# A change to a kernel

A Trainium2 kernel in raw Bass. Each change is traced through the code before it is run; then its result is given, and at the end why.

## The inputs

From the reference program:

~~~python
D_MODEL = 1024
BATCH = 1
SEQ = 1024
DEPTH = 2
GRID_W = 64
CTX_LEN = 256
RMS_EPS = 1e-6
DN_HEADS = 4
DN_DK = 128
DN_DV = 128
DN_CHUNK = 64
QKV_CONV = 3
SC_WIDTH = 512
SC_CONV = 3
DN_QK_W = DN_HEADS * DN_DK
DN_V_W = DN_HEADS * DN_DV
QKV_W = 2 * DN_QK_W + DN_V_W
C_GATE = QKV_W
C_ALPHA = C_GATE + DN_V_W
C_BETA = C_ALPHA + 2 * DN_HEADS
C_SC = C_BETA + 2 * DN_HEADS
IN0_COLS = C_SC + 3 * SC_WIDTH
MIX0_WIDTH = DN_V_W + SC_WIDTH
ATT_HEADS = 16
ATT_KV_HEADS = 4
GQA_GROUP = ATT_HEADS // ATT_KV_HEADS
ATT_HD = 64
WINDOW = 128
Q_BLOCK = 128
ROPE_BASE = 10000.0
IN1_COLS = (ATT_HEADS + 2 * ATT_KV_HEADS) * ATT_HD
MIX1_WIDTH = ATT_HEADS * ATT_HD
N_GROUPS = 4
EXPERTS_PER_GROUP = 8
N_EXPERTS = N_GROUPS * EXPERTS_PER_GROUP
TOP_K = 2
D_EXPERT = 512
MOE_BLOCK = 128
N_EVEN = (DEPTH + 1) // 2
N_ODD = DEPTH // 2
kernel_name = 'hybrid_deltanet_shortconv_swa_hmoe_prefix_dit'
F32 = jnp.float32
_drawn_inputs = setup_inputs
def setup_inputs(seed: int = 0) -> dict:
    key = jax.random.key(seed)
    ks = jax.random.split(key, 24)
    D = D_MODEL
    def nrm(k, shape, fan):
        return jax.random.normal(k, shape, F32) * (fan ** -0.5)
    def std(k, shape):
        return jax.random.normal(k, shape, F32)
    dt = jnp.exp(jax.random.uniform(ks[13], (N_EVEN, 2, DN_HEADS), F32,
                                    minval=math.log(1e-3), maxval=math.log(1e-1)))
    return {
        'x': std(ks[0], (BATCH, SEQ, D)),
        'c': std(ks[1], (BATCH, D)),
        'ctx': std(ks[2], (BATCH, CTX_LEN, D)),
        'c_ctx': std(ks[3], (D,)),
        'ada_w': nrm(ks[4], (DEPTH, D, 6 * D), D),
        'ada_b': 0.02 * std(ks[5], (DEPTH, 6 * D)),
        'norm_mix': 1.0 + 0.1 * std(ks[6], (DEPTH, D)),
        'norm_ffn': 1.0 + 0.1 * std(ks[7], (DEPTH, D)),
        'norm_final': 1.0 + 0.1 * std(ks[8], (D,)),
        'ab_w_in': nrm(ks[9], (N_EVEN, D, IN0_COLS), D),
        'ab_conv_qkv': nrm(ks[10], (N_EVEN, QKV_CONV, QKV_W), QKV_CONV),
        'ab_conv_sc': nrm(ks[11], (N_EVEN, SC_CONV, SC_WIDTH), SC_CONV),
        'ab_a_log': jnp.log(jax.random.uniform(ks[12], (N_EVEN, 2, DN_HEADS), F32, minval=1.0, maxval=16.0)),
        'ab_dt_bias': dt + jnp.log(-jnp.expm1(-dt)),
        'ab_out_norm': 1.0 + 0.1 * std(ks[14], (N_EVEN, DN_DV)),
        'ab_w_out': nrm(ks[15], (N_EVEN, MIX0_WIDTH, D), MIX0_WIDTH),
        'at_w_in': nrm(ks[16], (N_ODD, D, IN1_COLS), D),
        'at_sink': 0.5 * std(ks[17], (N_ODD, ATT_HEADS)),
        'at_w_out': nrm(ks[18], (N_ODD, MIX1_WIDTH, D), MIX1_WIDTH),
        'moe_w_group': nrm(ks[19], (DEPTH, D, N_GROUPS), D),
        'moe_w_expert': nrm(ks[20], (DEPTH, D, N_EXPERTS), D),
        'moe_w1': nrm(ks[21], (DEPTH, N_EXPERTS, D, D_EXPERT), D),
        'moe_w3': nrm(ks[22], (DEPTH, N_EXPERTS, D, D_EXPERT), D),
        'moe_w2': nrm(ks[23], (DEPTH, N_EXPERTS, D_EXPERT, D), D_EXPERT),
    }
def setup_inputs(seed=0):
    import zlib
    import numpy as np
    out = dict(_drawn_inputs(seed))
    spreads = {}
    factors = {'at_sink': 8.0}
    for name, (base, spread) in spreads.items():
        noise = np.random.default_rng([zlib.crc32(name.encode()), seed]).standard_normal(out[name].shape)
        drawn = base * np.exp(spread * noise) if base else spread * noise
        out[name] = jnp.asarray(drawn.astype(out[name].dtype))
    for name, factor in factors.items():
        out[name] = (out[name] * factor).astype(out[name].dtype)
    return out
~~~

## The kernel

This version passes the check below. Parts that the changes do not touch are left out, as marked.

~~~python
from contextlib import ExitStack, contextmanager
import numpy as np
import concourse.bass as bass
import concourse.mybir as mybir
F32 = mybir.dt.float32
I32 = mybir.dt.int32
U32 = mybir.dt.uint32
ACT = mybir.ActivationFunctionType
ALU = mybir.AluOpType
AX = mybir.AxisListType
P = 128
D = 1024
KC = D // P
SEQ, CTX = 1024, 256
# ... lines 15 to 19 left out
NH = 4
W0 = NH * P
ATT_H, ATT_KV, HD = 16, 4, 64
# ... lines 23 to 30 left out
UNIT = P // 2
# ... lines 32 to 35 left out
def primed(n):
    return n + PRIME
# ... lines 38 to 41 left out
    def __init__(self, eng, sem, per=0):
        self.eng, self.sem, self.per, self.base, self.n = eng, sem, per, 0, 0
# ... lines 44 to 64 left out
    def sb(self, name, shape, dt=F32):
        self.ids += 1
        return self.scopes[-1].enter_context(self.nc.sbuf_tensor(f"{name}_{self.ids}", list(shape), dt))
    def sem(self, name, start=PRIME):
        self.ids += 1
        sem = self.nc.alloc_semaphore(f"{name}_{self.ids}")
        self.sems[-1].append(sem)
        if start:
            self.unprimed.append(sem)
        return sem
    def block(self):
        for sem in self.unprimed:
# ... lines 77 to 90 left out
def ds(i, n):
    return bass.ds(i, n)
def modulation(k, l, block=None, banks_free=None):
# ... lines 94 to 119 left out
    if l == 0:
        @block.gpsimd
        def _(pool):
            pool.dma_start(k.eye[:], dr["const_eye"]).then_inc(h_in, 16)
# ... lines 124 to 130 left out
    def _(pe):
        pe.wait_ge(c_silu, 1)
        for g in range(GR):
# ... lines 134 to 137 left out
            for j in range(KC):
                pe.wait_ge(w_in[j], (g + 1) * 16)
                for q in RQ:
                    mm = pe.matmul(bank(g, q)[32 * q:32 * q + 2, :], sc[:, j, :],
                                   w[:, j, q * NW:(q + 1) * NW], start=(j == 0), stop=(j == KC - 1))
                mm.then_inc(piece_used, 1)
# ... lines 144 to 174 left out
def spread_row(k, eng, dst, l, v, m, done):
    row = k.dram["mods"][l, v:v + 1, m * D:(m + 1) * D]
    eng.dma_start(dst, row.to_broadcast([P, D])).then_inc(done, 16)
def norm_mod(k, l, which, first, aT=None, logits=None, early=None):
# ... lines 179 to 181 left out
    S = k.sb("shift_rows", [P, 2, D])
# ... lines 183 to 191 left out
    NL = GROUPS + NE
# ... lines 193 to 203 left out
    def _(sp):
# ... lines 205 to 209 left out
        if moe:
# ... lines 211 to 214 left out
            def body(i, n, v):
                for u in range(2):
                    sp.wait_ge(a_ready, primed(2 * n + u + 1))
                    sp.dma_start(dr["moe_x"][ds(i * 2 * P + u * P, P), :], a[u][:]).then_inc(a_stored[u], 16)
# ... lines 219 to 222 left out
    def _(act):
# ... lines 224 to 229 left out
        def body(i, n, v):
            for u in range(2):
# ... lines 232 to 234 left out
                for half in range(2):
# ... lines 236 to 240 left out
                    nc.scalar.copy(dst, src).then_inc(aT_ready, 1)
# ... lines 242 to 277 left out
    def _(pe):
# ... lines 279 to 281 left out
        def body(i, n, v):
# ... lines 283 to 289 left out
            if moe:
                pe.wait_ge(logits_taken, primed(2 * n))
                for u in range(2):
                    pe.wait_ge(aT_ready, primed(4 * n + 2 * u + 2))
                    for c in range(KC):
                        mm = pe.matmul(k.bank[4 + u][:, 0:NL], fT[:, u, c, :], wr[:, c, :],
                                       start=(c == 0), stop=(c == KC - 1))
                    mm.then_inc(logits_ready, 1)
        passes(pe, body)
def project0(k, aT):
# ... lines 300 to 312 left out
    ones, zero = k.sb("ones", [P, P]), k.sb("zero", [P, D])
# ... lines 314 to 318 left out
    consts_in, ones_set, pads_set = k.sem("consts_in"), k.sem("ones_set"), k.sem("pads_set")
# ... lines 320 to 336 left out
    def _(sp):
# ... lines 338 to 347 left out
        with sp.Fori(1, NH) as h:
            for j in range(PARTS):
                sp.wait_ge(z_ready[j % 2], primed((h - 1) * CNT[j % 2] + use(j) + 1))
                sp.dma_start(w[j][:], src[:, :, ds(h * P + COLS[j], P)]).then_inc(w_in[j], 16)
    def store_channels(eng, part, h):
# ... lines 353 to 355 left out
        eng.dma_start(out[CT:NT, :, ds(h * P, P)].rearrange("t p n -> p t n"),
                      z[:, LAT0:LAT0 + SEQ].rearrange("p (t n) -> p t n", n=P)).then_inc(y_stored, 16)
    @block.gpsimd
    def _(pool):
        nc.gpsimd.memset(ones[:], 1.0).then_inc(ones_set, 1)
# ... lines 361 to 363 left out
        pool.dma_start(more, zero[:].unsqueeze(1).to_broadcast([P, MAXP - 2 * NT, D])).then_inc(cleared, 16)
        with pool.Fori(0, NH) as h:
# ... lines 366 to 368 left out
            for n, part in enumerate((2, 3)):
                pool.wait_ge(turn_taken, primed(h * 6 + 3 * n + 3))
                pool.dma_start(dr["heads"][part, :, :, ds(h * P, P)].rearrange("t p n -> p t n"),
# ... lines 372 to 378 left out
    def _(pe):
        pe.wait_ge(wab_in, primed(16))
        pe.wait_ge(ones_set, primed(1))
        for t in range(NT):
            for j in range(KC):
                mm = pe.matmul(k.bank[7][:, t * 4 * NH:(t + 1) * 4 * NH], aT[:, j, t * P:(t + 1) * P], wab[:, j, :],
                               start=(j == 0), stop=(j == KC - 1))
        mm.then_inc(ab_ready, 1)
        pe.wait_ge(ab_taken, primed(1))
        def part(h, j):
# ... lines 389 to 392 left out
            for n, (at, width) in enumerate(SPANS):
                for c in range(KC):
                    mm = pe.matmul(k.bank[3 * s + n][:, 0:width], w[j][:, c, :], aT[:, c, at:at + width],
                                   start=(c == 0), stop=(c == KC - 1))
            mm.then_inc(z_ready[s], 1)
# ... lines 398 to 401 left out
        def norms(h, n):
            pe.wait_ge(sq_ready, primed(h * 2 + n + 1))
            for s, (at, width) in enumerate(SPANS):
                at += 2 if s else 0
                pe.matmul(aux(h, 3 * n + s)[:, 0:width], ones[:], y[:, at:at + width],
                          start=True, stop=True).then_inc(norm_ready, 1)
        def turns(h, n):
# ... lines 409 to 412 left out
            for g in range(3):
                to = aux(h, 6 + 3 * n + g)
                for q in range(min(4, NT - 4 * g)):
                    t = 4 * g + q
                    at = t * P + (2 if t >= CT else 0)
                    mm = pe.transpose(to[:, q * P:(q + 1) * P], z[:, at:at + P], k.eye[:])
                mm.then_inc(norm_ready, 1)
# ... lines 420 to 432 left out
    def _(act):
        act.wait_ge(ab_ready, primed(1))
        nc.scalar.copy(k.ab[:].rearrange("p t n -> p (t n)"), k.bank[7][:, 0:NT * 4 * NH]).then_inc(ab_taken, 1)
        act.wait_ge(pads_set, primed(1))
        def raw(h, j, dst):
            s = j % 2
            act.wait_ge(z_ready[s], primed(h * CNT[s] + use(j) + 1))
            for n, (at, width) in enumerate(SPANS):
                at += 3 if n else 1
                c = nc.scalar.copy(dst[:, at:at + width], k.bank[3 * s + n][:, 0:width])
# ... lines 443 to 453 left out
        def take_turns(h, n):
            act.wait_ge(bt_free, primed(h * 2 + n))
            for g in range(3):
                act.wait_ge(norm_ready, primed(h * AUX + 6 + 3 * n + g + 1))
                tiles = min(4, NT - 4 * g)
                nc.scalar.copy(bt[:, 4 * g:4 * g + tiles, :].rearrange("p t n -> p (t n)"),
                               k.bank[6 + g % 2 if n == 0 else 7 - g % 2][:, 0:tiles * P]).then_inc(turn_taken, 1)
        with act.Fori(0, NH) as h:
# ... lines 462 to 472 left out
            for m, (at, width) in enumerate(SPANS):
                c = nc.scalar.activation(k.gate[:, ds(h, 1), at:at + width].rearrange("p a n -> p (a n)"),
# ... lines 475 to 482 left out
    def _(dve):
# ... lines 484 to 489 left out
        def conv(h, taps, col):
            c = taps[:, :, ds(h + col, 1)].rearrange("p t a -> p (t a)")
# ... lines 492 to 510 left out
        with dve.Fori(0, NH) as h:
# ... lines 512 to 532 left out
            for n, (at, width) in enumerate(SPANS):
                c = nc.vector.tensor_tensor(k.short[:, ds(h, 1), at:at + width].rearrange("p a n -> p (a n)"),
# ... lines 535 to 538 left out
def delta_scan(k, oT):
    nc, dr = k.nc, k.dram
    R2 = range(2)
    merge = k.sb("merge", [P, 2, LEVELS, P])
    ones = k.sb("ones", [P, P])
# ... lines 544 to 552 left out
    KT, QT, K, V = per_step("KT"), per_step("QT"), per_step("K"), per_dir("V")
# ... lines 554 to 557 left out
    VB, R, VN, VD, S = per_dir("V_beta"), per_dir("R"), per_dir("v_new"), per_dir("v_decayed"), per_dir("S")
    consts_in, ones_set, state_set, stats = k.sem("consts_in"), k.sem("ones_set"), k.sem("state_set"), k.sem("stats")
# ... lines 560 to 564 left out
    g_rows, kk_ready, a_turned, p_ready, dt_ready = (sems(n) for n in ("g_rows", "kk_ready", "a_turned", "p_ready", "dt_ready"))
    ks_ready, vn_ready, o_ready, ds_ready = (sems(n) for n in ("ks_ready", "vn_ready", "o_ready", "ds_ready"))
    e_ready, at_ready, kq_ready, t_ready, pm_ready = (sems(n) for n in ("e_ready", "at_ready", "kq_ready", "t_ready", "pm_ready"))
    tt_ready, r_ready, vd_ready, o_added, s_ready = (sems(n) for n in ("tt_ready", "r_ready", "vd_ready", "o_added", "s_ready"))
# ... lines 569 to 572 left out
    bank = [[k.bank[4 * d + n][:].rearrange("p (h n) -> p h n", h=NH) for n in range(4)] for d in R2]
# ... lines 574 to 583 left out
    def stat(x, t, d):
        return (x[:, ds(t, 1), NH * d:NH * d + NH].rearrange("p a h -> p (a h)").unsqueeze(2)
                .to_broadcast([P, NH, P]))
    def all_heads(x):
        return x.unsqueeze(1).to_broadcast([P, NH, P])
# ... lines 589 to 591 left out
    def _(sp):
        sp.dma_start(merge[:], dr["const_merge"].rearrange("d l p n -> p d l n")).then_inc(consts_in, 16)
        sp.dma_start(alog[:], dr["ab_a_log"].rearrange("a d h -> a (d h)").to_broadcast([P, 2 * NH])).then_inc(consts_in, 16)
        sp.dma_start(dtb[:], dr["ab_dt_bias"].rearrange("a d h -> a (d h)").to_broadcast([P, 2 * NH])).then_inc(consts_in, 16)
        def body(s, i, u, tiles):
            for d in R2:
# ... lines 598 to 600 left out
                for part, dst in enumerate((QT, KT, K)):
                    sp.dma_start(dst[d][u][:].rearrange("p h n -> p (h n)"),
                                 dr["heads"][part, ds(tiles[d], 1)].rearrange("a p n -> p (a n)")).then_inc(tile_in[d][u], 16)
            for d in R2:
                sp.wait_ge(vb_ready[d], primed(s))
                sp.dma_start(V[d][:].rearrange("p h n -> p (h n)"),
                             dr["heads"][3, ds(tiles[d], 1)].rearrange("a p n -> p (a n)")).then_inc(v_in[d], 16)
        passes(sp, body)
    @block.gpsimd
    def _(pool):
        nc.gpsimd.memset(ones[:], 1.0).then_inc(ones_set, 1)
# ... lines 612 to 615 left out
        def body(s, i, u, tiles):
            for d in R2:
                pool.wait_ge(g_rows[d], primed(s))
                nc.gpsimd.tensor_tensor(GU[d][:], all_heads(k.tri[:, d, :]), stat(la, tiles[d], d), ALU.mult).then_inc(rows_in[d], 1)
                nc.gpsimd.tensor_tensor(BI[d][:], all_heads(k.eye[:]), stat(beta, tiles[d], d), ALU.mult).then_inc(rows_in[d], 1)
# ... lines 621 to 624 left out
            for d in R2:
# ... lines 626 to 629 left out
                nc.gpsimd.tensor_tensor(TT[d][:], all_heads(k.eye[:]), TT[d][:], ALU.subtract).then_inc(tt0_ready[d], 1)
            for d in R2:
# ... lines 632 to 634 left out
                pool.wait_ge(r_ready[d], primed(s))
                pool.wait_ge(o_ready[d], primed(s))
                nc.gpsimd.tensor_tensor(QTd[d][:], QT[d][u][:], EG[d][:], ALU.mult).then_inc(qtd_ready[d], 1)
                nc.gpsimd.tensor_tensor(VB[d][:], V[d][:], stat(beta, tiles[d], d), ALU.mult).then_inc(vb_ready[d], 1)
            for d in R2:
                pool.wait_ge(o_ready[d], primed(s + 1))
# ... lines 641 to 643 left out
    def _(act):
# ... lines 645 to 657 left out
        def body(s, i, u, tiles):
# ... lines 659 to 665 left out
            for d in R2:
                act.wait_ge(vn_ready[d], primed(s + 1))
                act.wait_ge(o_ready[d], primed(s))
                nc.scalar.copy(VN[d][:], bank[d][1]).then_inc(vn_copied[d], 1)
        passes(act, body)
    @block.vector
    def _(dve):
        dve.wait_ge(consts_in, primed(48))
        prep = Steps(dve, prep_order)
        bias = dtb[:].unsqueeze(1).to_broadcast(ST)
# ... lines 676 to 679 left out
        prep.link(nc.vector.scalar_tensor_tensor(out=la[:], in0=la[:], scalar=-1.0,
                                                 in1=alog[:].unsqueeze(1).to_broadcast(ST), op0=ALU.mult, op1=ALU.mult))
# ... lines 682 to 694 left out
        def body(s, i, u, tiles):
# ... lines 696 to 709 left out
            for d in R2:
                dve.wait_ge(a_turned[d], primed(s + 1))
                st.link(nc.vector.tensor_tensor(T[d][:], bank[d][0], all_heads(merge[:, d, 0, :]), ALU.mult))
                nc.vector.tensor_tensor(T[d][:], all_heads(k.eye[:]), T[d][:], ALU.subtract).then_inc(t_ready[d], 1)
            for n in range(MERGES):
                for d in R2:
                    dve.wait_ge(p_ready[d], primed(s * MERGES + n + 1))
# ... lines 717 to 730 left out
            for d in R2:
# ... lines 732 to 734 left out
                nc.vector.tensor_tensor(R[d][:], VB[d][:], R[d][:], ALU.subtract).then_inc(r_ready[d], 1)
# ... lines 736 to 738 left out
            for d in R2:
                o = oT[:, :, ds(tiles[d] * P, P)]
                dve.wait_ge(o_ready[d], primed(s + 1))
# ... lines 742 to 749 left out
    def _(pe):
        pe.wait_ge(ones_set, primed(1))
# ... lines 752 to 754 left out
        pe.matmul(flat[0][2][:, 0:2 * NT * NH], ones[:], la[:].rearrange("p t h -> p (t h)"),
# ... lines 756 to 758 left out
        def heads(to, lhs, rhs, start=True, stop=True):
            for h in range(NH):
                mm = pe.matmul(to[:, h, :], lhs[:, h, :], rhs[:, h, :], start=start, stop=stop)
            return mm
        def body(s, i, u, tiles):
            for d in R2:
                pe.wait_ge(rows_in[d], primed(2 * s + 2))
                pe.wait_ge(r_ready[d], primed(s))
                pe.wait_ge(vd_ready[d], primed(s))
                pe.wait_ge(vn_copied[d], primed(s))
                pe.matmul(flat[d][0][:], ones[:], GU[d][:].rearrange("p h n -> p (h n)"), start=True, stop=True)
                pe.matmul(flat[d][1][:], ones[:], BI[d][:].rearrange("p h n -> p (h n)"), start=True,
# ... lines 771 to 777 left out
            for d in R2:
                pe.wait_ge(at_ready[d], primed(s + 1))
                pe.wait_ge(eg_ready[d], primed(s + 1))
                for h in range(NH):
                    mm = pe.transpose(bank[d][0][:, h, :], AT[d][:, h, :], k.eye[:])
                mm.then_inc(a_turned[d], 1)
            for n in range(MERGES):
                for d in R2:
# ... lines 786 to 789 left out
                    heads(bank[d][1], AT[d], T[d]).then_inc(p_ready[d], 1)
# ... lines 791 to 801 left out
            for d in R2:
                pe.wait_ge(r_ready[d], primed(s + 1))
                pe.wait_ge(tt_ready[d], primed((s + 1) * MERGES))
                heads(bank[d][1], TT[d], R[d]).then_inc(vn_ready[d], 1)
            for d in R2:
                pe.wait_ge(vn_copied[d], primed(s + 1))
                pe.wait_ge(qtd_ready[d], primed(s + 1))
                for h in range(NH):
                    pe.matmul(bank[d][2][:, h, :], S[d][:, h, :], QTd[d][:, h, :], start=True, stop=False)
                    mm = pe.matmul(bank[d][2][:, h, :], VN[d][:, h, :], KQ[d][:, h, :], start=False, stop=True)
                mm.then_inc(o_ready[d], 1)
# ... lines 813 to 816 left out
def gate_heads(k, oT, early):
    nc, dr = k.nc, k.dram
    ones, wn = k.sb("ones", [P, P]), k.sb("out_norm", [P, 1])
    sq, r = k.sb("squares", [P, 3, 512]), k.sb("rstd", [P, 3, 512])
    w_in, ones_set, sq_ready, sum_ready = k.sem("w_in"), k.sem("ones_set"), k.sem("sq_ready"), k.sem("sum_ready")
# ... lines 822 to 824 left out
    def span(x, h, at, width):
        return x[:, ds(h, 1), at:at + width].rearrange("p a n -> p (a n)")
# ... lines 827 to 831 left out
    def _(pool):
        nc.gpsimd.memset(ones[:], 1.0).then_inc(ones_set, 1)
# ... lines 834 to 848 left out
    def _(pe):
        pe.wait_ge(ones_set, primed(1))
        with pe.Fori(0, NH) as h:
            for n, (at, width) in enumerate(SPANS):
                pe.wait_ge(sq_ready, primed(h * 3 + n + 1))
                pe.wait_ge(mean_ready, primed(h * 3))
                pe.matmul(k.bank[n][:, 0:width], ones[:], sq[:, n, 0:width], start=True, stop=True).then_inc(sum_ready, 1)
# ... lines 856 to 873 left out
def project_out(k, l, first, lhs, weights):
# ... lines 875 to 885 left out
    def _(pe):
        pe.wait_ge(w_in, primed(weights.all_in))
        for n, t in enumerate(tiles):
            if n >= 2:
                pe.wait_ge(y_scaled, primed(2 * n - 2))
            for half in range(2):
                for c in range(KC):
                    mm = pe.matmul(k.bank[2 * (n % 2) + half][:], lhs(c, t), w[:, c, half * 512:(half + 1) * 512],
                                   start=(c == 0), stop=(c == KC - 1))
                mm.then_inc(y_ready, 1)
# ... lines 896 to 919 left out
def route(k, first, logits, slots, wts, table):
# ... lines 921 to 924 left out
    ones, strict = k.sb("ones", [P, P]), k.sb("strict", [P, P])
# ... lines 926 to 952 left out
    def _(sp):
        sp.dma_start(ramp[:], dr["const_ramp"].to_broadcast([P, P])).then_inc(c_in, 16)
    @block.gpsimd
    def _(pool):
        nc.gpsimd.memset(ones[:], 1.0).then_inc(consts, 1)
        nc.gpsimd.tensor_tensor(strict[:], k.tri[:, 0, :], k.eye[:], ALU.subtract).then_inc(consts, 1)
# ... lines 959 to 976 left out
    def _(pe):
# ... lines 978 to 981 left out
        pe.matmul(k.bank[1][:, 0:T * NE], ones[:], flat, start=True, stop=True).then_inc(counted, 1)
    @block.vector
    def _(dve):
        V = nc.vector
        st = Steps(dve, order)
        G, E = logits[:, :, 0:GROUPS], logits[:, :, GROUPS:].rearrange("p t (g e) -> p t g e", g=GROUPS)
        def cols(x, n):
            return x.unsqueeze(2).to_broadcast([P, T, n])
        def rows(x, n):
            return x[:, 0:n].unsqueeze(1).to_broadcast([P, T, n])
# ... lines 992 to 1002 left out
        st.link(V.tensor_tensor(big[:], E, gh[:].unsqueeze(3).to_broadcast([P, T, GROUPS, PER]), ALU.mult))
# ... lines 1004 to 1012 left out
        for c in range(2):
            st.link(V.tensor_tensor(hot[:, c].rearrange("p t (g e) -> p t g e", g=GROUPS),
                                    gh[:].unsqueeze(3).to_broadcast([P, T, GROUPS, PER]),
                                    eh[:, c].unsqueeze(2).to_broadcast([P, T, GROUPS, PER]), ALU.mult))
# ... lines 1017 to 1031 left out
        st.link(V.tensor_tensor(over[:], run[:].unsqueeze(2).to_broadcast([P, NE, MOST]),
                                thresholds[:].unsqueeze(1).to_broadcast([P, NE, MOST]), ALU.is_gt))
        st.link(V.tensor_reduce(units[:], over[:], AX.X, ALU.add))
        st.link(V.tensor_tensor_scan(incl[:], ones[:, 0:NE], units[:], 0.0, ALU.mult, ALU.add))
        st.link(V.tensor_tensor(excl[:], incl[:], units[:], ALU.subtract))
        st.link(V.tensor_scalar(excl[:], excl[:], float(UNIT), None, ALU.mult))
        st.link(V.tensor_tensor(pos[:], pos[:], excl[:].unsqueeze(1).to_broadcast([P, T, NE]), ALU.add))
# ... lines 1039 to 1044 left out
        st.link(V.tensor_tensor_scan(rank_upto[:], ones[:, 0:NE], active[:], 0.0, ALU.mult, ALU.add))
        st.link(V.tensor_tensor(rank[:], rank_upto[:], active[:], ALU.subtract))
        R = slice(0, NE)
        by_rank = ramp[:, R].unsqueeze(2).to_broadcast([P, NE, NE])
        st.link(V.tensor_tensor(cmp[:, R], rank_upto[:].unsqueeze(1).to_broadcast([P, NE, NE]), by_rank, ALU.is_le))
# ... lines 1050 to 1052 left out
        st.link(V.tensor_tensor(cmp[:, R], rank[:].unsqueeze(1).to_broadcast([P, NE, NE]), by_rank, ALU.is_le))
        st.link(V.tensor_tensor(cmp[:, R], cmp[:, R], units[:].unsqueeze(1).to_broadcast([P, NE, NE]), ALU.mult))
        st.link(V.tensor_reduce(last_unit[:], cmp[:, R], AX.X, ALU.add))
        st.link(V.tensor_scalar(thresholds2[:], ramp[:, 0:MAXP], 2.0, None, ALU.mult))
        st.link(V.tensor_tensor(blocks_of[:], last_unit[:].unsqueeze(2).to_broadcast([P, NE, MAXP]),
                                thresholds2[:].unsqueeze(1).to_broadcast([P, NE, MAXP]), ALU.is_gt))
# ... lines 1059 to 1064 left out
        st.link(V.tensor_tensor(cmp[:], far[:].unsqueeze(1).to_broadcast([P, U, NE]),
                                ramp[:, 0:U].unsqueeze(2).to_broadcast([P, U, NE]), ALU.is_le))
# ... lines 1067 to 1071 left out
        for r in range(RING):
            if r:
                st.link(V.tensor_scalar(triple[:], triple[:], 1.0, None, ALU.add))
            st.link(V.tensor_tensor(cmp[:, :, 0:NR], owner[:].unsqueeze(2).to_broadcast([P, U, NR]),
                                    triple[:].unsqueeze(1).to_broadcast([P, U, NR]), ALU.is_ge))
            st.link(V.tensor_reduce(rounds[:, r], cmp[:, :, 0:NR], AX.X, ALU.add))
        per = tf[:, Table.OF_BLOCK:].rearrange("p (b n) -> p b n", n=Table.PER)
        st.link(V.scalar_tensor_tensor(out=owner[:], in0=rounds[:, 0], scalar=-float(RING), in1=owner[:], op0=ALU.mult, op1=ALU.add))
# ... lines 1080 to 1083 left out
        st.link(V.tensor_tensor(cmp[:, 0:B], tf[:, Table.BLOCKS_UPTO:Table.BLOCKS_UPTO + NE].unsqueeze(1).to_broadcast([P, B, NE]),
                                ramp[:, 0:B].unsqueeze(2).to_broadcast([P, B, NE]), ALU.is_le))
# ... lines 1086 to 1090 left out
        for u in range(2):
# ... lines 1092 to 1094 left out
            st.link(V.tensor_tensor(cmp[:, 0:B, 0:NR], nxt[:].unsqueeze(2).to_broadcast([P, B, NR]),
                                    triple[:].unsqueeze(1).to_broadcast([P, B, NR]), ALU.is_ge))
# ... lines 1097 to 1102 left out
def experts(k, l, first, table):
    nc, dr = k.nc, k.dram
    R2, RR = range(2), range(RING)
# ... lines 1106 to 1128 left out
    def _(sp):
        def entry(base, m, lo, hi):
            return sp.value_load(table[0:1, ds(m + base, 1)], min_val=lo, max_val=hi)
        def load13(m, r, wait=True):
            e = entry(Table.EXPERT, m, 0, NE - 1)
            used = entry(Table.BLOCKS_UPTO, m - RING, 1, MAXP) if wait else None
            for half, name in enumerate(("moe_w1", "moe_w3")):
                if wait:
                    sp.wait_ge((xw1_ready, up_ready)[half], primed(used))
                sp.dma_start(w13[:, r, half, :], dr[name][l, ds(e, 1)].rearrange("a (p j) n -> p (a j n)", p=P)).then_inc(w13_in[r], 16)
        active = sp.value_load(table[0:1, Table.ACTIVE:Table.ACTIVE + 1], min_val=1, max_val=NE)
        sp.wait_ge(idx_in, 16)
        load13(0, 0, wait=False)
# ... lines 1142 to 1150 left out
    def _(pool):
# ... lines 1152 to 1154 left out
        def gather(j):
            if not isinstance(j, int) or j:
                pool.wait_ge(x_in, j * 16)
            nc.gpsimd.tensor_copy(one[:], idx[:, ds(j, 1)]).then_inc(idx_ready, 1)
# ... lines 1159 to 1167 left out
    X, UP, HT, Y = (0, 1), (2, 3), 4, (5, 6)
    @block.tensor
    def _(pe):
        def entry(j, n, hi):
            return pe.value_load(table[0:1, ds(j * Table.PER + (Table.OF_BLOCK + n), 1)], min_val=0, max_val=hi)
# ... lines 1173 to 1176 left out
        def turn_x(j):
# ... lines 1178 to 1181 left out
            for c in range(KC):
                t = pe.transpose(k.bank[X[c // 4]][:, (c % 4) * P:(c % 4 + 1) * P], x[:, c:D:KC], k.eye[:])
            t.then_inc(x_turned, 1)
        def turn_h(j):
            pe.wait_ge(h_ready, primed(j + 1))
            for c in range(FC):
                t = pe.transpose(k.bank[HT][:, c * P:(c + 1) * P], h[:, c:FF:FC], k.eye[:])
# ... lines 1189 to 1191 left out
        def up(j, buf, loads):
# ... lines 1193 to 1196 left out
            def products(r):
                for half in R2:
                    for c in range(KC):
                        for u in R2:
                            mm = pe.matmul(k.bank[UP[half]][u * UNIT:(u + 1) * UNIT, :], xT[:, c, u * UNIT:(u + 1) * UNIT],
                                           w13[:, r if u else ds(buf[0], 1), half, c * FF:(c + 1) * FF].rearrange(
                                               "p n -> p n" if u else "p a n -> p (a n)"),
                                           start=(c == 0), stop=(c == KC - 1))
                    mm.then_inc((xw1_ready, up_ready)[half], 1)
            by_buffer(buf[1], products)
        def down(j):
# ... lines 1208 to 1213 left out
            def products(r):
                for half in R2:
                    for c in range(FC):
                        for u in R2:
                            at = c * D + half * 512
                            mm = pe.matmul(k.bank[Y[half]][u * UNIT:(u + 1) * UNIT, :], hT[:, c, u * UNIT:(u + 1) * UNIT],
                                           w2[:, r if u else ds(buf[0], 1), at:at + 512].rearrange(
                                               "p n -> p n" if u else "p a n -> p (a n)"),
                                           start=(c == 0), stop=(c == FC - 1))
                    mm.then_inc((y0_mm, y_mm)[half], 1)
# ... lines 1224 to 1239 left out
    def _(act):
# ... lines 1241 to 1246 left out
        def turned(j):
# ... lines 1248 to 1250 left out
            nc.scalar.copy(*copy_xT(0)).then_inc(xT_act, 1)
        def second(j):
            act.wait_ge(y_mm, primed(j + 1))
            act.wait_ge(y_stored, primed(j * 16))
            nc.scalar.copy(y[:, 512:], k.bank[Y[1]][:]).then_inc(y_act, 1)
            act.wait_ge(y_act, primed(j + 1))
            act.wait_ge(y_dve, primed(j + 1))
            act.dma_start(dr["moe_y"][ds(j * P, P), :], y[:]).then_inc(y_stored, 16)
        def value(column, lo, hi):
            return act.value_load(table[0:1, ds(column, 1)], min_val=lo, max_val=hi)
        def load2(rank, r):
            e = value(rank + Table.EXPERT, 0, NE - 1)
            act.dma_start(w2[:, r, :], dr["moe_w2"][l, ds(e, 1)].rearrange("a (p j) n -> p (a j n)", p=P)).then_inc(w2_in[r], 16)
# ... lines 1264 to 1316 left out
def combine(k, l, first, slots, wts, final=False):
    nc, dr, H = k.nc, k.dram, k.H
    R2 = range(2)
# ... lines 1320 to 1331 left out
    def _(sp):
        for v in R2:
            spread_row(k, sp, g[:, v, :], l, v, 5, g_in)
        if final:
            sp.dma_start(w[:], dr["norm_final"].rearrange("(a n) -> a n", a=1).to_broadcast([P, D])).then_inc(w_in, 16)
# ... lines 1337 to 1407 left out
def project1(k, aT, weights):
    nc, dr = k.nc, k.dram
    R2 = range(2)
    QW, KW = ATT_H * HD, ATT_KV * HD
    RH = (QW + KW) // HD
    NF = HD // 4
# ... lines 1414 to 1416 left out
    kd = [k.sb(f"k_twice{s}", [P, ATT_KV, 2, HD]) for s in R2]
# ... lines 1418 to 1450 left out
    def _(pe):
        pe.wait_ge(w_in, primed(weights.all_in))
        def project(t):
# ... lines 1454 to 1456 left out
            for g in ((2,) if t < CT else (0, 1, 2)):
                for c in range(KC):
                    mm = pe.matmul(k.bank[3 * s + g][:], aT[:, c, t * P:(t + 1) * P], w[:, c, g * 512:(g + 1) * 512],
                                   start=(c == 0), stop=(c == KC - 1))
            mm.then_inc(z_ready, 1)
        def turn(t):
            s = t % 2
            pe.wait_ge(kd_ready, primed(t + 1))
            for g in ((2,) if t < CT else (0, 1, 2)):
# ... lines 1466 to 1468 left out
                for q in range(4):
# ... lines 1470 to 1472 left out
                    mm = pe.transpose(k.bank[6 + r % 2][:, q * P:(q + 1) * P], src, k.eye[:])
                mm.then_inc(turned, 1)
# ... lines 1475 to 1480 left out
    def _(act):
        for t in range(NT + 1):
            if t < NT:
# ... lines 1484 to 1487 left out
                for g in ((2,) if t < CT else (0, 1, 2)):
                    c = nc.scalar.copy(z[s][:, g * 512:(g + 1) * 512], k.bank[3 * s + g][:])
# ... lines 1490 to 1499 left out
                nc.scalar.copy(kd[s][:], keys.unsqueeze(2).to_broadcast([P, ATT_KV, 2, HD])).then_inc(kd_ready, 1)
            if t > 0:
                u = t - 1
                for g in ((2,) if u < CT else (0, 1, 2)):
                    r = rounds(u) + (g if u >= CT else 0)
                    act.wait_ge(turned, primed(r + 1))
                    nc.scalar.copy(out[u % 2][:, 4 * g:4 * g + 4, :].rearrange("p c n -> p (c n)"),
                                   k.bank[6 + r % 2][:]).then_inc(taken, 1)
    def halves(t):
        s = t % 2
        u = z[s][:, 0:QW + KW].rearrange("p (h a b f) -> p h a b f", a=2, b=2, f=NF)
        cos, sin = (rope[:, t - CT, n].unsqueeze(1).to_broadcast([P, RH, 2, NF]) for n in R2)
# ... lines 1512 to 1535 left out
def attend(k, att, early):
    nc, dr = k.nc, k.dram
    R2 = range(2)
    W, C = 3 * P, CTX
    PAIRS, KVS = ATT_H // 2, ATT_KV
    M, KM = 2 * PAIRS, 2 * KVS
    PASSES = LT // 2
    SCALE = HD ** -0.5
    q, kw = [k.sb(f"q{u}", [P, PAIRS, P]) for u in R2], [k.sb(f"k_win{u}", [P, 3, KVS, P]) for u in R2]
    vw, band = [k.sb(f"v_win{u}", [P, 3, KVS * HD]) for u in R2], [k.sb(f"band{u}", [P, W]) for u in R2]
    kc, vc = k.sb("k_ctx", [P, KVS, C]), k.sb("v_ctx", [P, CT, KVS * HD])
# ... lines 1547 to 1559 stand in the diff
        return [k.bank[3 * (m % 2) + n] for n in range(3)]
    def fill(m, r):
        return 7 * (m // 2) + 3 * (m % 2) + r
    def wait_fill(pe, n, f):
        g, x = (f - 2) // 7, (f - 2) % 7
        if f < 2:
            pe.wait_ge(pt_dve, primed(n * M))
            pe.wait_ge(o_taken, primed(n * KM))
        elif x == 6:
            pe.wait_ge(o_taken, primed(n * KM + g + 1))
        elif x % 3 == 2:
            pe.wait_ge(pt_dve, primed(n * M + 2 * g + x // 3 + 1))
        else:
            pe.wait_ge(pt_act, primed(n * 2 * M + 4 * g + 2 * (x // 3) + x % 3 + 1))
    @block.sync
    def _(sp):
        for t in range(CT):
            sp.dma_start(kc[:, :, t * P:(t + 1) * P], dr["att_k"][LT + 2 + t].rearrange("p (h n) -> p h n", h=KVS)).then_inc(ctx_in, 16)
        sp.dma_start(vc[:], dr["att_v"][LT + 2:].rearrange("t p n -> p t n")).then_inc(ctx_in, 16)
        sp.dma_start(sink[:], dr["at_sink"].to_broadcast([P, ATT_H])).then_inc(ctx_in, 16)
        def load(b, u):
            sp.dma_start(q[u][:].rearrange("p c n -> p (c n)"), dr["att_q"][ds(b, 1)].rearrange("a p n -> p (a n)")).then_inc(blk_in[u], 16)
            sp.dma_start(kw[u][:].rearrange("p t h n -> p t (h n)"), dr["att_k"][ds(b, 3)].rearrange("t p n -> p t n")).then_inc(blk_in[u], 16)
            sp.dma_start(vw[u][:], dr["att_v"][ds(b, 3)].rearrange("t p n -> p t n")).then_inc(blk_in[u], 16)
            sp.dma_start(band[u][:], dr["const_band"][ds(b, 1)].rearrange("a p n -> p (a n)")).then_inc(blk_in[u], 16)
        for u in R2:
            load(u, u)
        early.load(sp)
        with sp.Fori(1, PASSES) as i:
            for u in R2:
                sp.wait_ge(o_ready, primed((i - 1) * KM + (u + 1) * KVS))
                load(i * 2 + u, u)
# ... lines 1592 to 1597 stand in the diff
            pe.wait_ge(p_ready, primed(n * M + m - 1 if m >= 2 else n * M))
            if m % PAIRS == 0:
                pe.wait_ge(blk_in[u], primed(n * 64 + 64))
            rows = [slice(HD * h, HD * h + HD) for h in R2]
            pe.matmul(b[2][:, 0:C], q[u][rows[0], c, :], kc[rows[0], kv, :], start=True, stop=True).then_inc(ctx0_ready, 1)
            pe.matmul(b[1][:, 0:W], q[u][rows[1], c, :], kw[u][rows[1], :, kv, :], start=True, stop=True)
            pe.matmul(b[0][:, 0:W], q[u][rows[0], c, :], kw[u][rows[0], :, kv, :], start=True, stop=True)
            pe.wait_ge(ctx0_ready, primed(n * M + m + 1))
            pe.matmul(b[2][:, C:2 * C], q[u][rows[1], c, :], kc[rows[1], kv, :], start=True, stop=True).then_inc(s_ready, 1)
        def turn(n, m):
            for r in range(3):
# ... lines 1609 to 1615 stand in the diff
                mm.then_inc(turned, 1)
        def output(n, m):
            g = m // 2
# ... lines 1619 to 1627 stand in the diff
                    mm = pe.matmul(to[HD * h:HD * h + HD, 0:2 * P], v, pt[g % 2][:, c, h, :, :],
                                   start=(c == 0), stop=(c == 4))
            mm.then_inc(o_ready, 1)
        with pe.Fori(0, PASSES) as n:
            scores(n, 0)
            scores(n, 1)
            for m in range(M):
                if m + 2 < M:
                    scores(n, m + 2)
                turn(n, m)
                if m % 2:
                    output(n, m)
    @block.scalar
    def _(act):
        act.wait_ge(ctx_in, primed(64))
        def exponentials(n, m):
            s, x = m % 2, small[m % 2]
            b = logit_banks(m)
            act.wait_ge(max_ready, primed(n * M + m + 1))
            act.wait_ge(turned, primed(3 * (n * M) + 3 * (m - 1) if m >= 2 else n * (3 * M)))
            act.wait_ge(inv_ready, primed(n * M + m - 1 if m >= 2 else n * M))
            nc.scalar.activation(x["sink_part"][:], x["sink_part"][:], ACT.Exp)
            for h in R2:
                nc.scalar.activation(pr[s][:, h, 0:W], sm[s][:, h, :], ACT.Exp, bias=x["neg_max"][:, h:h + 1],
                                     scale=SCALE, accum_out=x["sum_win"][:, h:h + 1])
                e = nc.scalar.activation(pr[s][:, h, W:], b[2][:, h * C:(h + 1) * C], ACT.Exp,
                                         bias=x["neg_max"][:, h:h + 1], scale=SCALE, accum_out=x["sum_ctx"][:, h:h + 1])
            e.then_inc(p_ready, 1)
        with act.Fori(0, PASSES) as n:
            exponentials(n, 0)
            for m in range(M):
                if m + 1 < M:
                    exponentials(n, m + 1)
                for h in R2:
                    act.wait_ge(turned, primed(n * (3 * M) + 3 * m + h + 1))
                    g = m // 2
                    if m % 2 == 0 and h == 0:
# ... lines 1665 to 1677 stand in the diff
        dve.wait_ge(ctx_in, primed(64))
        V.tensor_scalar(sink8[:], sink[:], 1.0 / SCALE, None, ALU.mult).then_inc(sink_set, 1)
        dve.wait_ge(sink_set, primed(1))
        st = Steps(dve, order, M * 4)
        def maxima(n, m):
            u, x, b = m // PAIRS, small[m % 2], logit_banks(m)
            if m % PAIRS == 0:
                dve.wait_ge(blk_in[u], primed(n * 64 + 64))
            dve.wait_ge(s_ready, primed(n * M + m + 1))
            heads = slice(2 * (m % PAIRS), 2 * (m % PAIRS) + 2)
            V.tensor_reduce(x["max_ctx"][:], b[2][:].rearrange("p (h n) -> p h n", h=2), AX.X, ALU.max)
            for h in R2:
                r = V.tensor_tensor_reduce(out=sm[m % 2][:, h, :], in0=b[h][:, 0:W], in1=band[u][:], scale=1.0,
                                           scalar=-3e38, op0=ALU.add, op1=ALU.max, accum_out=x["max_win"][:, h:h + 1])
            st.link(r)
            st.link(V.tensor_tensor(x["max_ctx"][:], x["max_ctx"][:], x["max_win"][:], ALU.max))
            st.link(V.tensor_tensor(x["max_ctx"][:], x["max_ctx"][:], sink8[:, heads], ALU.max))
            st.link(V.tensor_scalar(x["neg_max"][:], x["max_ctx"][:], -SCALE, None, ALU.mult))
            V.tensor_tensor(x["sink_part"][:], sink[:, heads], x["neg_max"][:], ALU.add).then_inc(max_ready, 1)
# ... lines 1697 to 1709 stand in the diff
            maxima(n, 1)
            for m in range(M):
                g = m // 2
                u, kv = g // KVS, g % KVS
                divide(n, m)
                if m + 2 < M:
                    maxima(n, m + 2)
                dve.wait_ge(turned, primed(n * (3 * M) + 3 * m + 3))
                if m % 2 == 0:
                    dve.wait_ge(o_ready, primed(n * KM + g - 1 if g >= 2 else n * KM))
                V.tensor_copy(pt[g % 2][:, 4, :, m % 2, :],
# ... lines 1721 to 1728 stand in the diff
    tri = np.stack([i[:, None] <= i[None, :], i[:, None] >= i[None, :]]).astype(np.float32)
    merge = np.zeros((2, LEVELS, P, P), np.float32)
    for n in range(LEVELS):
        pair = (i[:, None] >> (n + 1)) == (i[None, :] >> (n + 1))
        for d, low in enumerate((i[:, None] > i[None, :], i[:, None] < i[None, :])):
            merge[d, n] = pair & low & ((i[:, None] >> n) != (i[None, :] >> n))
    nf = HD // 4
    inv = np.power(np.float32(10000.0), -np.arange(nf, dtype=np.float32) / np.float32(nf)).astype(np.float32)
    pos = np.arange(SEQ)
    angle = np.stack([(pos // 64).astype(np.float32)[:, None] * inv, (pos % 64).astype(np.float32)[:, None] * inv], 1)
    rope = np.stack([np.cos(angle), np.sin(angle)], 1).astype(np.float32)
# ... lines 1740 to 1742 left out
    return {
        "const_eye": np.eye(P, dtype=np.float32),
# ... lines 1745 to 1750 left out
def build(nc, dram):
    k = Kernel(nc, dram)
    with k.scope():
        k.bank = [k.scopes[-1].enter_context(nc.psum_tensor(f"bank{b}", [P, 512], F32)) for b in range(8)]
        k.H = k.sb("H", [P, NT, D])
        k.eye = k.sb("eye", [P, P])
# ... lines 1757 to 1787 left out
        with k.scope():
            att = k.sb("att", [P, KC, SEQ])
            w_out = Early(k, "at_w_out", (0, 1))
            with k.scope():
                attend(k, att, w_out)
            with k.scope():
                project_out(k, 1, CT, lambda c, t: att[:, c, (t - CT) * P:(t - CT + 1) * P], w_out)
# ... lines 1795 to 1798 left out
def kernel(**inputs):
# ... lines 1800 to 1806 left out
    for name, shape, dt in (
# ... lines 1808 to 1812 left out
        ("att_v", (NT + 2, P, ATT_KV * HD), F32),
# ... lines 1814 to 1821 left out
~~~

## The check

Each version is built for the chip and then run in the instruction-level simulator with its race detector on. The run must end, and the outputs must be finite and agree with the reference within bounds. A version can fail by a data race, a semaphore race, a deadlock, NaN or inf, wrong values, a read of memory that it has not written, or a refusal by the build. The simulator fills memory that was never written with NaN and refuses most reads of bytes that still belong to an earlier tile. The race detector takes semaphore waits and drains, with what follows from them, as order. Queue order serves between TensorE's matmuls and transposes, except in the row-tile case below; on another engine it does not order a compute instruction's write after an earlier compute instruction's read, whatever the distance. It also counts as data races, when nothing orders them, two engines on one PSUM bank and 32-partition quadrant, reads included; two matmuls from different row tiles of one tiling mode into one bank and quadrant; and two Pool instructions in which different Q7 cores both read or both write the same 16 partitions, the cores being counted from each operand's start partition. A wait on an engine's compute instruction covers its earlier compute instructions. Most reads of SBUF or PSUM bytes last written under another tensor's name are refused, padding included.

## Change 1, to the kernel above

~~~diff
--- before.py
+++ after.py
@@ -1547,13 +1547,16 @@
     sink, sink8 = k.sb("sink", [P, ATT_H]), k.sb("sink_scaled", [P, ATT_H])
     sm, pr = [k.sb(f"masked{s}", [P, 2, W]) for s in R2], [k.sb(f"probs{s}", [P, 2, W + C]) for s in R2]
     pt = [k.sb(f"probsT{s}", [P, 5, 2, 2, P]) for s in R2]
+    rb = [k.sb(f"inv_rows{s}", [P, 2, P]) for s in R2]
+    ones, dg = k.sb("ones", [P, HD]), [k.sb(f"diag{s}", [P, 2, 2, P]) for s in R2]
     small = [{n: k.sb(f"{n}{s}", [P, 2]) for n in ("max_win", "max_ctx", "neg_max", "sum_win", "sum_ctx",
                                                       "sink_part", "den")} for s in R2]
     ctx_in, blk_in = k.sem("ctx_in"), [k.sem(f"blk_in{u}") for u in R2]
     ctx0_ready = k.sem("ctx0_ready")
     s_ready, max_ready, p_ready, order = k.sem("s_ready"), k.sem("max_ready"), k.sem("p_ready"), k.sem("dve_order")
-    inv_ready, scaled0, scaled1, sink_set = k.sem("inv_ready"), k.sem("scaled0"), k.sem("scaled1"), k.sem("sink_set")
+    inv_ready, diag_ready, ones_set, sink_set = k.sem("inv_ready"), k.sem("diag_ready"), k.sem("ones_set"), k.sem("sink_set")
     turned, pt_act, pt_dve = k.sem("turned"), k.sem("pt_act"), k.sem("pt_dve")
+    r_ready, r_copied = k.sem("r_ready"), k.sem("r_copied")
     o_ready, o_taken, den_order = k.sem("o_ready"), k.sem("o_taken"), k.sem("den_order")
     block = k.block()
     def logit_banks(m):
@@ -1592,6 +1595,7 @@
     @block.tensor
     def _(pe):
         pe.wait_ge(ctx_in, primed(64))
+        pe.wait_ge(ones_set, primed(1))
         def scores(n, m):
             u, kv, c = m // PAIRS, (m % PAIRS) // 2, m % PAIRS
             b = logit_banks(m)
@@ -1609,7 +1613,7 @@
                 f = fill(m, r)
                 wait_fill(pe, n, f)
                 for h in ((r,) if r < 2 else R2):
-                    pe.wait_ge((scaled0, scaled1)[h], primed(n * M + m + 1))
+                    pe.wait_ge(p_ready, primed(n * M + m + 1))
                     for c in (range(4) if r < 2 else (4,)):
                         at = c * P if r < 2 else h * P
                         mm = pe.transpose(k.bank[6 + f % 2][:, at:at + P], pr[m % 2][:, h, c * P:(c + 1) * P], k.eye[:])
@@ -1619,9 +1623,13 @@
             u, kv = g // KVS, g % KVS
             f = fill(m, 3)
             wait_fill(pe, n, f)
+            to = k.bank[6 + f % 2]
+            pe.wait_ge(diag_ready, primed(n * M + m + 1))
+            for h in R2:
+                mm = pe.matmul(to[HD * h:HD * h + HD, 2 * P:4 * P], ones[:], dg[g % 2][:, h, :, :], start=True, stop=True)
+            mm.then_inc(r_ready, 1)
             pe.wait_ge(pt_act, primed(n * 2 * M + 2 * m + 2))
             pe.wait_ge(pt_dve, primed(n * M + m + 1))
-            to = k.bank[6 + f % 2]
             for c in range(5):
                 for h in R2:
                     v = vw[u][:, c, kv * HD:(kv + 1) * HD] if c < 3 else vc[:, c - 3, kv * HD:(kv + 1) * HD]
@@ -1665,13 +1673,21 @@
                         act.wait_ge(o_ready, primed(n * KM + g - 1 if g >= 2 else n * KM))
                     nc.scalar.copy(pt[g % 2][:, 0:4, h, m % 2, :],
                                    k.bank[6 + fill(m, h) % 2][:].rearrange("p (c n) -> p c n", c=4)).then_inc(pt_act, 1)
+                if m % 2:
+                    act.wait_ge(r_ready, primed(n * KM + g + 1))
+                    act.wait_ge(o_taken, primed(n * KM + g - 1 if g >= 2 else n * KM))
+                    nc.scalar.copy(rb[g % 2][:], k.bank[6 + fill(m, 3) % 2][:, 2 * P:4 * P].rearrange("p (c n) -> p c n", c=2)).then_inc(r_copied, 1)
     @block.gpsimd
     def _(pool):
+        nc.gpsimd.memset(ones[:], 1.0).then_inc(ones_set, 1)
         with pool.Fori(0, PASSES) as n:
             for m in range(M):
+                g = m // 2
                 pool.wait_ge(inv_ready, primed(n * M + m + 1))
-                nc.gpsimd.tensor_tensor(pr[m % 2][:, 0, :], pr[m % 2][:, 0, :],
-                                        small[m % 2]["den"][:, 0:1].to_broadcast([P, W + C]), ALU.mult).then_inc(scaled0, 1)
+                if m % 2 == 0:
+                    pool.wait_ge(o_ready, primed(n * KM + g - 1 if g >= 2 else n * KM))
+                nc.gpsimd.tensor_tensor(dg[g % 2][:, :, m % 2, :], k.eye[:].unsqueeze(1).to_broadcast([P, 2, P]),
+                                        small[m % 2]["den"][:].unsqueeze(2).to_broadcast([P, 2, P]), ALU.mult).then_inc(diag_ready, 1)
     @block.vector
     def _(dve):
         V = nc.vector
@@ -1697,13 +1713,12 @@
         def divide(n, m):
             x = small[m % 2]
             dve.wait_ge(p_ready, primed(n * M + m + 1))
+            dve.wait_ge(diag_ready, primed(n * M + m - 1 if m >= 2 else n * M))
             V.tensor_tensor(x["den"][:], x["sum_win"][:], x["sum_ctx"][:], ALU.add).then_inc(den_order, 1)
             dve.wait_ge(den_order, primed((n * M + m) * 2 + 1))
             V.tensor_tensor(x["den"][:], x["den"][:], x["sink_part"][:], ALU.add).then_inc(den_order, 1)
             dve.wait_ge(den_order, primed((n * M + m) * 2 + 2))
             V.reciprocal(x["den"][:], x["den"][:]).then_inc(inv_ready, 1)
-            dve.wait_ge(inv_ready, primed(n * M + m + 1))
-            V.tensor_scalar(pr[m % 2][:, 1, :], pr[m % 2][:, 1, :], x["den"][:, 1:2], None, ALU.mult).then_inc(scaled1, 1)
         with dve.Fori(0, PASSES) as n:
             st.at(n)
             maxima(n, 0)
@@ -1721,8 +1736,10 @@
                               k.bank[6 + fill(m, 2) % 2][:, 0:2 * P].rearrange("p (h n) -> p h n", h=2)).then_inc(pt_dve, 1)
                 if m % 2:
                     dve.wait_ge(o_ready, primed(n * KM + g + 1))
-                    V.tensor_copy(att[:, 2 * kv:2 * kv + 2, ds(n * (2 * P) + u * P, P)],
-                                  k.bank[6 + fill(m, 3) % 2][:, 0:2 * P].rearrange("p (c n) -> p c n", c=2)).then_inc(o_taken, 1)
+                    dve.wait_ge(r_copied, primed(n * KM + g + 1))
+                    V.tensor_tensor(att[:, 2 * kv:2 * kv + 2, ds(n * (2 * P) + u * P, P)],
+                                    k.bank[6 + fill(m, 3) % 2][:, 0:2 * P].rearrange("p (c n) -> p c n", c=2),
+                                    rb[g % 2][:], ALU.mult).then_inc(o_taken, 1)
             st.end()
 def constants():
     i = np.arange(P)
~~~

### Trace

1. The diff, hunk by hunk.
- Buffers: adds `rb` (2 × [P,2,P], 2 KiB per partition in all), `ones` [P,64] (256 B) and `dg` (2 × [P,2,2,P], 4 KiB).
- Semaphores: `scaled0` and `scaled1` go; `diag_ready`, `ones_set`, `r_ready` and `r_copied` come.
- PE start: waits `ones_set`.
- `turn`: the wait on `scaled0/1` becomes `p_ready` at n*M+m+1.
- `output`: moves `to` up, waits `diag_ready`, and issues two matmuls into columns 256:512 of bank 6+f%2, raising `r_ready`. The old matmuls to columns 0:256 follow.
- ACT: on odd m, copies those columns into `rb[g%2]`, raising `r_copied`.
- Pool: sets `ones`; builds `dg` from `k.eye` and `den` instead of scaling `pr`.
- `divide`: adds a `diag_ready` wait and drops the scaling of `pr`.
- DVE: the last copy becomes a multiply by `rb[g%2]`.

2. Constants and arithmetic. PAIRS=8, M=16, KVS=4, KM=8, PASSES=4. `dg[:, h, m%2, :]` is diag(1/den[h]) for that m. With `ones` as stationary operand, each output row holds the column sums, so row i, column q is 1/den of query q for that head. Head h goes to partitions 64h to 64h+63, columns ordered (m%2, query). The output uses `pt[..., h, m%2, :]` in the same order and partitions. Probabilities are unnormalised in `pt`, and the final multiply supplies the division. The layout agrees.

3. Operand rules and first writes. Pool reads `k.eye`, `den` and writes `dg`, all SBUF. The DVE multiply has one PSUM input and one SBUF input, within the limit of one PSUM tensor input. The matmul is 256 fp32 columns in one bank. `ones` is written by `memset` before `ones_set`, which PE waits for. `dg` gets both m%2 halves before the `diag_ready` wait at m+1 for odd m. `rb` is written before the `r_copied` wait at g+1. Growth is 6.25 KiB per partition; the full total cannot be formed because other buffers are left out.

4. Do the accumulation bits suffer? The `ones` matmuls use start=True and stop=True and are finished groups. The output's c=0 matmul then clears the bits of the bank over its quadrants, not the data, as the Trainium skill's PSUM page states. Columns 256:512 keep their values, and the two heads use different quadrants. No loss.

5. Are the removed waits needed elsewhere? `turn` reads `pr[m%2]` after `p_ready`, and ACT alone now writes `pr`. The next writer, `exponentials(m+2)`, waits `turned` at 3(m+1), which covers `turn(m)` and earlier. `sink_part` and the sums are read by `divide`, and `exponentials` waits `inv_ready`. Those close.

6. `den` and `dg` reuse. DVE rewrites `den` of slot m%2 after `diag_ready` n*M+m-1, which covers Pool's read at m-2. At m=0, 1 the wait is n*M, the whole earlier pass. Pool rewrites `dg[g%2]` at even m after `o_ready` n*KM+g-1, i.e. output g-2; its `ones` matmuls precede that output on PE. For g=2 the value is 1, output 0. For n=1, g=0 it is 8, the whole first pass. Ordered.

7. `rb` reuse. ACT waits `o_taken` n*KM+g-1, which says the DVE multiply of g-2 is done; for g=7 that is 6, group 5. Ordered.

8. Could it deadlock? At n=0, m=1, PE's `output` uses f=fill(1,3)=6. In `wait_fill`, x=4, so it waits `pt_act` 4g+2+1+1=4. ACT makes those four copies before its `r_ready` wait. `diag_ready` 2 needs `inv_ready` 2, which needs `p_ready` 2, and `exponentials(0,1)` is issued at m=0. PE then raises `r_ready` 1 and ACT goes on. DVE waits `o_ready` 1 and `r_copied` 1, neither of which needs DVE again beyond `pt_dve` 2, issued earlier. At m=15, f=55 and `pt_act` 32 follow the same pattern. No cycle.

9. Bank 6+f%2 between R and the output. At m=1 the bank is 6. PE runs the `ones` matmuls, then `.then_inc(r_ready, 1)`, then `pe.wait_ge(pt_act, primed(n * 2 * M + 2 * m + 2))`, value 4, and `pe.wait_ge(pt_dve, primed(n * M + m + 1))`, value 2. Then it writes columns 0:256 of bank 6. ACT, once `r_ready` is 1, reads columns 256:512 of bank 6. Is ACT's read ordered before PE's next writes?

10. Candidates for that order. `pt_act` 4 is raised by ACT's h=1 copy, issued before the `rb` copy, so it says nothing about it; `wait_fill` had even already required it. `pt_dve` 2 comes from the `V.tensor_copy` into `pt[..., 4, ...]`, issued before DVE's `r_copied` wait, and that copy waits only `turned` and `o_ready` of earlier groups. PE has no wait on `r_copied`. The only waiter on `r_copied` is DVE, after `o_ready`. In the other direction, ACT does not wait for `o_ready` g+1 before the `rb` copy.

11. So the PE output matmuls and ACT's PSUM read of the same bank, on partitions 0 to 127, have no order either way. The disjoint columns do not help: the Trainium skill's PSUM page says a collision goes by bank × quadrant, reads included. It recurs at every odd m, and the `r_ready` increment releases both sides at about the same time.

12. The remaining place is the DVE multiply, which reads the bank after `o_ready` and `r_copied`, so after both PE and ACT. The next fill, f+2, has x=6 and waits `o_taken` g+1. That covers ACT's read too, through `r_copied`. No second fault.

13. Weighing. Arithmetic, reuse, operand legality and progress hold on the printed lines. The unordered pair in steps 9 to 11 is present on every schedule, first at n=0, m=1 in bank 6. The forecast is a data race, a PSUM bank conflict between ACT's `rb` copy and PE's output matmuls.

Verdict before the run: it fails with a data race (chance of passing: 4 in 100).

### Result

The version failed with a data race.

~~~text
PsumBankConflict: PSUM bank conflict (core 0): PE WRITE(bank6) and the earlier Activation READ(bank6) both use PSUM bank 6, partitions 0-31, and nothing orders them: the earlier instruction is Activation instruction #596 and engine PE is only synchronized with Activation instructions through #595.
Prior Instruction I-10850 : ACT TensorCopy wait:S[o_taken_520]>=R[Activation_tmp_10816] out=[dt.float32@inv_rows0_483_set:[[256, 128], [1, 256]]] in=[dt.float32@bank6_set+256:[[512, 128], [1, 256]]]  update:S[r_copied_518]++1
Current Instruction I-10246 :  PE Matmult wait:S[pt_dve_516]>=R[PE_tmp_10168] out=[dt.float32@bank6_set:[[512, 64], [1, 256]]] in=[dt.float32@probsT0_481_set:[[2560, 128], [1, 256]], dt.float32@v_win0_469_set:[[768, 128], [1, 64]]] start_tensor_calc=True stop_tensor_calc=False tile_size=(128, 64) tile_position=(0, 0) 
~~~

## Trying a fix

Steps 9 to 11 found this: the PE write is `output`'s c=0, h=0 matmul (`probsT0`, `v_win0`, bank6), and Activation #596 is the `inv_rows0` copy, one past the covered #595. PE needs a wait on `r_copied` before its output matmuls.

~~~diff
--- before.py
+++ after.py
@@ -1629,4 +1629,5 @@
                 mm = pe.matmul(to[HD * h:HD * h + HD, 2 * P:4 * P], ones[:], dg[g % 2][:, h, :, :], start=True, stop=True)
             mm.then_inc(r_ready, 1)
+            pe.wait_ge(r_copied, primed(n * KM + g + 1))
             pe.wait_ge(pt_act, primed(n * 2 * M + 2 * m + 2))
             pe.wait_ge(pt_dve, primed(n * M + m + 1))
~~~

The wait counts one `rb` copy per group, 8 per pass, so ACT's read ends before PE writes the bank again. ACT's copy needs `r_ready` g+1, which PE raises beforehand, and `o_taken` g-1 from an earlier group, so no cycle forms. No space is added. A hidden fault later in the multiply or the new buffers is the remaining risk, and it looks small. Chance of passing: 92 in 100.

The patched version passed the check.

The run passed, so it confirms the order that the wait on `r_copied` adds and that the later reuse and multiply hide no second fault from this check; the patched version was not run on a chip. The patch cures the fault. The overlap of ACT's `rb` copy with the output matmuls, which it ends, was the fault itself. Another place, not run, is the `rb` copy itself, with a wait on `o_ready` g+1 in ACT.

## Why change 1 failed

The deciding rule is in the check and on the Trainium skill's PSUM page: two engines conflict by bank and 32-partition quadrant, reads included, whichever columns they touch. Before the change only DVE read the output's bank in that fill, after `o_ready`, and the next fill waited for `o_taken`, so nothing read the bank while PE wrote the output.

A chip could be harmed: by the PSUM page an overlap raises `PSUM_COLLISION` and the read mostly returns wrong data. How often the streams overlap was not measured.

The trace in hindsight. Steps 9 to 11 decided it and hold: the same bank, a `pt_act` value raised before the `rb` copy, and no PE wait on `r_copied` ahead of the output matmuls. Recounted: fill(1,3)=6 gives x=4 and `pt_act` 4; fill(15,3)=55 gives `pt_act` 32; fill 8 has x=6 and waits `o_taken` 1. One clause is loose: step 11 says that the `r_ready` increment releases both sides, but only ACT waits on `r_ready`, and PE goes on in its own queue once `pt_act` and `pt_dve` allow it. The verdict does not rest on that clause. The first run stopped at the conflict, so it did not settle the reuse and progress steps; the patched version keeps the `rb`, `dg` and `den` waits of steps 6 and 7 and passed with them.

To carry over. When a second product is placed in unused columns of a PSUM bank and another engine reads it, check that waits order that read against every other matmul into the same bank and quadrant, directly or through a third engine, since separate columns do not separate accesses within a bank and quadrant. Either side may wait: here PE on `r_copied` before the output, and the next fill on `o_taken`, which follows `r_copied`.
